# A change to a kernel

A Trainium2 kernel in Tile for eight cores. Each change is traced through the code before it is run; then its result is given, and at the end why.

## The reference

~~~python
import jax, jax.numpy as jnp
from jax import lax
import numpy as np
D_MODEL = 1024
BATCH = 1
SEQ = 512
DEPTH = 1
N_META = 16
N_HEADS = 16
HEAD_DIM = 64
D_ATTN = N_HEADS * HEAD_DIM
D_CONV = D_MODEL
CONV_WIDTH = 31
D_FF = 4 * D_MODEL
Q_BLOCK = 128
RMS_EPS = 1e-6
LN_EPS = 1e-5
PART_SIZES = [D_ATTN, D_ATTN, D_ATTN, N_HEADS, 2 * D_CONV, D_MODEL, D_MODEL]
PART_OFFSETS = [int(o) for o in np.cumsum([0] + PART_SIZES)]
N_IN = PART_OFFSETS[-1]
kernel_name = "fox_conformer_parallel_gated_hybrid"
def rms_norm(x, g):
    xf = x.astype(jnp.float32)
    y = xf * lax.rsqrt(jnp.mean(xf * xf, axis=-1, keepdims=True) + RMS_EPS)
    return (y * g.astype(jnp.float32)).astype(x.dtype)
def layer_norm(x, g, b):
    xf = x.astype(jnp.float32)
    mu = jnp.mean(xf, axis=-1, keepdims=True)
    xc = xf - mu
    var = jnp.mean(xc * xc, axis=-1, keepdims=True)
    y = xc * lax.rsqrt(var + LN_EPS) * g.astype(jnp.float32) + b.astype(jnp.float32)
    return y.astype(x.dtype)
def forgetting_attention(q, k, v, fg_logit):
    T = q.shape[1]
    scale = HEAD_DIM ** -0.5
    log_f = jax.nn.log_sigmoid(fg_logit.astype(jnp.float32))
    cum = jnp.transpose(jnp.cumsum(log_f, axis=1), (0, 2, 1))
    starts = [0] + list(range(N_META, T, Q_BLOCK))
    ends = starts[1:] + [T]
    outs = []
    for q0, q1 in zip(starts, ends):
        s = jnp.einsum('bqhd,bkhd->bhqk', q[:, q0:q1], k[:, :q1]).astype(jnp.float32) * scale
        s = s + cum[:, :, q0:q1, None] - cum[:, :, None, :q1]
        causal = jnp.arange(q0, q1)[:, None] >= jnp.arange(q1)[None, :]
        s = jnp.where(causal, s, -jnp.inf)
        p = jax.nn.softmax(s, axis=-1).astype(v.dtype)
        outs.append(jnp.einsum('bhqk,bkhd->bqhd', p, v[:, :q1]))
    return jnp.concatenate(outs, axis=1)
def causal_depthwise_conv(u, w, b):
    C = u.shape[-1]
    y = lax.conv_general_dilated(
        u, w[:, None, :].astype(u.dtype), window_strides=(1,),
        padding=((CONV_WIDTH - 1, 0),), dimension_numbers=('NWC', 'WIO', 'NWC'),
        feature_group_count=C)
    return y + b.astype(u.dtype)
def setup_float32(seed: int = 0) -> dict:
    key = jax.random.key(0)
    ks = jax.random.split(key, 20)
    nrm = lambda k, shape, fan_in: jax.random.normal(k, shape, jnp.float32) * (fan_in ** -0.5)
    gain = lambda k, shape: 1.0 + 0.02 * jax.random.normal(k, shape, jnp.float32)
    small = lambda k, shape: 0.02 * jax.random.normal(k, shape, jnp.float32)
    return {
        "x": jax.random.normal(ks[0], (BATCH, SEQ, D_MODEL), jnp.float32),
        "meta_tokens": jax.random.normal(ks[1], (N_META, D_MODEL), jnp.float32),
        "norm_mix_gain": gain(ks[2], (DEPTH, D_MODEL)),
        "w_in": nrm(ks[3], (DEPTH, D_MODEL, N_IN), D_MODEL),
        "b_forget": jax.random.uniform(ks[4], (DEPTH, N_HEADS), jnp.float32, 1.0, 6.0),
        "w_attn_out": nrm(ks[5], (DEPTH, D_ATTN, D_MODEL), D_ATTN),
        "b_glu": small(ks[6], (DEPTH, 2 * D_CONV)),
        "conv_dw_w": nrm(ks[7], (DEPTH, CONV_WIDTH, D_CONV), CONV_WIDTH),
        "conv_dw_b": small(ks[8], (DEPTH, D_CONV)),
        "conv_ln_gain": gain(ks[9], (DEPTH, D_CONV)),
        "conv_ln_bias": small(ks[10], (DEPTH, D_CONV)),
        "w_conv_out": nrm(ks[11], (DEPTH, D_CONV, D_MODEL), D_CONV),
        "b_conv_out": small(ks[12], (DEPTH, D_MODEL)),
        "w_out": nrm(ks[13], (DEPTH, D_MODEL, D_MODEL), D_MODEL),
        "norm_mlp_gain": gain(ks[14], (DEPTH, D_MODEL)),
        "w_mlp_up": nrm(ks[15], (DEPTH, D_MODEL, D_FF), D_MODEL),
        "w_mlp_down": nrm(ks[16], (DEPTH, D_FF, D_MODEL), D_FF),
        "final_norm_gain": gain(ks[17], (D_MODEL,)),
    }
def reference_float32(x, meta_tokens, norm_mix_gain, w_in, b_forget, w_attn_out, b_glu,
              conv_dw_w, conv_dw_b, conv_ln_gain, conv_ln_bias, w_conv_out, b_conv_out,
              w_out, norm_mlp_gain, w_mlp_up, w_mlp_down, final_norm_gain):
    B = x.shape[0]
    meta = jnp.broadcast_to(meta_tokens[None].astype(x.dtype), (B, N_META, D_MODEL))
    h_res = jnp.concatenate([meta, x], axis=1)
    T = h_res.shape[1]
    o = PART_OFFSETS
    for l in range(DEPTH):
        hn = rms_norm(h_res, norm_mix_gain[l])
        w_l = w_in[l]
        part = lambda i: hn @ w_l[:, o[i]:o[i + 1]]
        q = part(0).reshape(B, T, N_HEADS, HEAD_DIM)
        k = part(1).reshape(B, T, N_HEADS, HEAD_DIM)
        v = part(2).reshape(B, T, N_HEADS, HEAD_DIM)
        fg = part(3) + b_forget[l]
        glu_in = part(4) + b_glu[l]
        gate_attn = jax.nn.sigmoid(part(5))
        gate_conv = jax.nn.sigmoid(part(6))
        a = forgetting_attention(q, k, v, fg).reshape(B, T, D_ATTN) @ w_attn_out[l]
        u = glu_in[..., :D_CONV] * jax.nn.sigmoid(glu_in[..., D_CONV:])
        c = causal_depthwise_conv(u, conv_dw_w[l], conv_dw_b[l])
        c = jax.nn.silu(layer_norm(c, conv_ln_gain[l], conv_ln_bias[l]))
        c = c @ w_conv_out[l] + b_conv_out[l]
        h_res = h_res + (gate_attn * a + gate_conv * c) @ w_out[l]
        hn = rms_norm(h_res, norm_mlp_gain[l])
        h_res = h_res + jnp.square(jax.nn.relu(hn @ w_mlp_up[l])) @ w_mlp_down[l]
    y = rms_norm(h_res, final_norm_gain)
    return y[:, N_META:]
_drawn_inputs = setup_float32
def setup_float32(seed=0):
    import zlib
    import numpy as np
    out = dict(_drawn_inputs(seed))
    spreads = {}
    factors = {'norm_mix_gain': 5.721,
     'b_glu': 7.921,
     'conv_dw_b': 14.712,
     'conv_ln_gain': 27.247,
     'conv_ln_bias': 27.649,
     'b_conv_out': 19.56,
     'norm_mlp_gain': 8.851,
     'final_norm_gain': 8.203}
    for name, (base, spread) in spreads.items():
        noise = np.random.default_rng([zlib.crc32(name.encode()), seed]).standard_normal(out[name].shape)
        drawn = base * np.exp(spread * noise) if base else spread * noise
        out[name] = __import__('jax').numpy.asarray(drawn.astype(out[name].dtype))
    for name, factor in factors.items():
        out[name] = (out[name] * factor).astype(out[name].dtype)
    return out
def setup_inputs():
    return {k: jnp.asarray(v).astype(jnp.bfloat16) for k, v in setup_float32(0).items()}
def reference(**inputs):
    out = reference_float32(**{k: v.astype(jnp.float32) for k, v in inputs.items()})
    return jax.tree.map(lambda v: v.astype(jnp.bfloat16), out)
~~~

## The kernel

This version passes the check below. Parts that the changes do not touch are left out, as marked.

~~~python
import contextlib
from concourse import mybir
import concourse.bass as bass
import concourse.tile as tile
BF = mybir.dt.bfloat16
F32 = mybir.dt.float32
ACT = mybir.ActivationFunctionType
OP = mybir.AluOpType
AX = mybir.AxisListType
C8 = ("core_a", "core_b", "hbm")
G = [list(range(8))]
NEG = -1.0e30
def input_shard_spec():
    return {
        "w_mlp_up": (None, None, C8),
        "w_mlp_down": (None, C8, None),
        "conv_dw_w": (None, None, C8),
        "conv_dw_b": (None, C8),
        "b_forget": (None, C8),
    }
def kernel(tc, ins, outs):
    nc = tc.nc
    out = outs[0][0]
    P = 128
    x = ins["x"][0]
    w_in = ins["w_in"][0]
    E = mybir.EngineType
# ... lines 28 to 34 stand in the diff
            return pp.tile(shape, dt, name="ps", tag="ps")
        xt = [T([P, 1024], BF, f"xt{i}") for i in range(4)]
        xm = T([16, 1024], BF, "xm")
# ... lines 38 to 53 stand in the diff
            t = T([P, 8, n], BF, name)
            nc.sync.dma_start(out=t[:], in_=wr[:, :, bass.ds(col, n)])
            return t
        wvf = T([P, 8, 130], BF, "wvf")
        nc.sync.dma_start(out=wvf[:, :, 0:128], in_=wr[:, :, bass.ds(pid * 128 + 2048, 128)])
        nc.sync.dma_start(out=wvf[:, :, 128:130], in_=wr[:, :, bass.ds(pid * 2 + 3072, 2)])
        wgb = wload("wgb", pid * 128 + 4112)
        wga = wload("wga", pid * 128 + 3088)
        nc.sync.dma_start(out=sv2[32:34, :],
                          in_=ins["b_glu"][0].rearrange("(a c) -> a c", a=2)[:, bass.ds(pid * 128, 128)])
        wk = wload("wk", pid * 128 + 1024)
        nc.sync.dma_start(out=sv2[0:8, :], in_=rows("norm_mlp_gain"))
        nc.sync.dma_start(out=sv2[8:16, :], in_=rows("conv_ln_gain"))
# ... lines 67 to 73 stand in the diff
            nc.sync.dma_start(out=xo[t * 16:(t + 1) * 16, :], in_=x[bass.ds(pid * 16 + t * 128, 16), :])
        class Big:
            def __init__(self, name, src, kk, n):
                self.t = T([P, kk, n], BF, name)
                v = src.rearrange("(k p) n -> p k n", p=P)
                self.todo = [(self.t[:, k, c:c + 512], v[:, k, c:c + 512]) for k in range(kk) for c in range(0, n, 512)]
            def go(self, n=99):
                for _ in range(min(n, len(self.todo))):
                    o, i_ = self.todo.pop(0)
                    nc.sync.dma_start(out=o, in_=i_)
        Wao = Big("wao", ins["w_attn_out"][0], 8, 1024)
        Wco = Big("wco", ins["w_conv_out"][0], 8, 1024)
        Wup = Big("wup", ins["w_mlp_up"][0], 8, 512)
# ... lines 87 to 104 stand in the diff
            inc = cc.remote_dma_broadcast_einops(dst, src, remote_sem=sem, **kw)
            cc.wait_inc(sem, inc, acquire=[dst])
        A2A = dict(rearrange="R p S f -> S p R f")
        identf = T([P, P], F32, "identf")
        nc.gpsimd.memset(identf[:], 0.0)
        nc.gpsimd.affine_select(out=identf[:], in_=identf[:], compare_op=OP.not_equal, fill=1.0, base=0,
                                pattern=[[-1, P]], channel_multiplier=1)
        zer = T([P, 528], BF, "zer")
        nc.vector.memset(zer[:], 0.0)
        ones = T([P, P], BF, "ones")
        nc.vector.memset(ones[:], 1.0)
        onesf = T([P, P], F32, "onesf")
        nc.vector.memset(onesf[:], 1.0)
        ident = T([P, P], BF, "ident")
        nc.vector.tensor_copy(ident[:], identf[:])
        mh = T([P, 5], F32, "mh")
        nc.vector.memset(mh[:], -0.5)
        ss = T([P, 5], F32, "ss")
        nc.vector.memset(ss[:], 1.0)
        rs = T([P, 5], F32, "rs")
        junk = T([P, 1024], BF, "junk")
# ... lines 126 to 138 stand in the diff
        nc.vector.memset(prf[:, 4, :], 0.0)
        epsc = T([P, 1], F32, "epsc")
        nc.vector.memset(epsc[:], 1e-6)
        nc.scalar.activation(out=junk[:, 0:1], in_=onesf[:, 0:1], func=ACT.Sqrt)
# ... lines 143 to 164 stand in the diff
                                    base=2 - f, pattern=[[-4, 9], [1, 4]], channel_multiplier=1)
        nc.gpsimd.affine_select(out=sel[:, :, 36:37], in_=sel[:, :, 36:37], compare_op=OP.not_equal, fill=1.0,
# ... lines 167 to 179 stand in the diff
                nc.tensor.matmul(wu[:], lhsT=zer[:, 0:P], rhs=zer[:, 0:512], start=True, stop=True)
        warm(6)
        def sumsq(i, n, t, eng):
            if eng == "a":
                nc.scalar.activation(out=junk[0:n, :], in_=t[:], func=ACT.Square, accum_out=ss[0:n, i:i + 1])
            else:
                nc.vector.scalar_tensor_tensor(out=junk2[0:n, :], in0=t[:], scalar=1.0, in1=t[:], op0=OP.mult,
                                               op1=OP.mult, accum_out=ss[0:n, i:i + 1])
        hn = T([P, 8, 528], BF, "hn")
        misc = PS([P, 288], BF)
        psm = misc[:, 0:128].rearrange("p (k q) -> p k q", q=16)
        svp = misc[:, 128:136]
        wsp = PS([P, 4, 37])
        pst = [[PS([P, 4, 256], BF) for _ in range(2)] for _ in range(2)]
        def tr(i):
            for k in range(8):
                nc.tensor.transpose(pst[i // 2][k // 4][:, k % 4, (i % 2) * 128:(i % 2) * 128 + 128],
                                    xt[i][:, k * 128:(k + 1) * 128], ident[:])
# ... lines 198 to 236 stand in the diff
                                    in1=wS[:, g, 0:36].unsqueeze(2).to_broadcast([P, 36, 32]), op=OP.mult)
        nc.scalar.activation(out=rs[:], in_=ss[:], func=ACT.Sqrt, bias=epsc[:], scale=1.0 / 1024)
        nc.vector.reciprocal(rs[:], rs[:])
        nc.scalar.activation(out=junk[:, 0:1], in_=onesf[:, 0:1], func=ACT.Exp)
        for g in range(4):
            mkband(g)
        def proj(w, meta=None):
            a = PS([P, 512])
            for k in range(8):
                nc.tensor.matmul(a[:], lhsT=w[:, k], rhs=hn[:, k, 16:528], start=(k == 0), stop=(k == 7))
            if meta is not None:
                for k in range(8):
                    nc.tensor.matmul(meta, lhsT=w[:, k], rhs=hn[:, k, 0:16], start=(k == 0), stop=(k == 7))
            return a
        v1 = PS([P, 3, 130])
        v2 = PS([P, 2, 130])
        for i in range(5):
            o = v1[:, i, :] if i < 3 else v2[:, i - 3, :]
            c0 = 16 + i * 128 if i < 4 else 0
            for k in range(8):
                nc.tensor.matmul(o, lhsT=hn[:, k, c0:c0 + 128], rhs=wvf[:, k, :], start=(k == 0), stop=(k == 7))
        mt = PS([P, 6, 16])
# ... lines 259 to 270 left out
        vparts = ((v1[:], 128, 0, 3), (v2[:, 0:1, :], 128, 3, 4), (v2[0:16, 1:2, :], 16, 4, 5))
        for (src, n, i0, i1) in vparts:
# ... lines 273 to 281 left out
        nc.scalar.activation(out=junk[:, 0:1], in_=mh[:, 0:1], func=ACT.Exp)
        gm = proj(wgb, mt[:, 1, :])
        R = T([P, 528], F32, "R")
        rp = PS([P, 512])
        for i in range(5):
            n = 128 if i < 4 else 16
            o = rp[:, i * 128:(i + 1) * 128] if i < 4 else mt[:, 3, :]
            for e in range(2):
                nc.tensor.matmul(o, lhsT=ones[:], rhs=rd[:, e, i, 0:n], start=(e == 0), stop=(e == 1))
        nc.vector.tensor_copy(R[:, 16:528], rp[:])
        nc.vector.tensor_copy(R[:, 0:16], mt[:, 3, :])
        svp2 = PS([P, 34], BF)
        nc.tensor.transpose(svp2[:], sv2[:], ident[0:34, 0:34])
        svc = T([P, 34], F32, "svc")
        nc.vector.tensor_copy(svc[:], svp2[:])
        g_mlp, ln_g, ln_b, b_co = (svc[:, 8 * j:8 * j + 8] for j in range(4))
# ... lines 298 to 300 left out
        gbs = T([P, 528], F32, "gbs")
        gt = T([P, 528], F32, "gt")
        ga_s = T([P, 528], F32, "ga_s")
# ... lines 304 to 312 stand in the diff
        nc.vector.tensor_scalar(out=nlf[:, 4, :], in0=nlf[:, 4, :], scalar1=m16[:], scalar2=None, op0=OP.mult)
        nc.vector.tensor_copy(prf[:, 0, :], nlf[:, 4, :])
        for i in range(3):
            nc.vector.tensor_tensor(out=prf[:, i + 1, :], in0=prf[:, i, :], in1=nlf[:, i, :], op=OP.add)
        am = proj(wga, mt[:, 2, :])
        nc.vector.tensor_tensor(out=ga_s[:, 16:528], in0=am[:], in1=R[:, 16:528], op=OP.mult)
        nc.vector.tensor_tensor(out=ga_s[:, 0:16], in0=mt[:, 2, :], in1=R[:, 0:16], op=OP.mult)
        nc.vector.tensor_scalar(out=ga_s[:], in0=ga_s[:], scalar1=bga, scalar2=None, op0=OP.add)
        nc.vector.scalar_tensor_tensor(out=ub[:, :, 4:136].rearrange("p f m -> p m f"),
                                       in0=gt[:].rearrange("p (m f) -> p m f", f=4), scalar=1.0,
                                       in1=ga_s[:].rearrange("p (m f) -> p m f", f=4), op0=OP.add, op1=OP.mult)
# ... lines 324 to 326 left out
        Wao.go()
        Wco.go(10)
        km = proj(wk, mt[:, 0, :])
# ... lines 330 to 335 stand in the diff
        for s_ in range(3):
            for h in range(2):
                nc.vector.tensor_copy(hlp[:, :, CR[h] + s_], res[:, :, h])
            if s_ < 2:
                for h in range(2):
                    nc.vector.tensor_tensor(out=res[:, :, h], in0=res[:, :, h], in1=hlp[:, :, CR[h] + s_],
                                            op=OP.subtract)
        for h in range(2):
# ... lines 344 to 369 stand in the diff
            nc.tensor.matmul(r1[:, i * 128:(i + 1) * 128], lhsT=hlp[:, i, :], rhs=ident[:], start=True, stop=True)
        nc.tensor.matmul(r2[:], lhsT=hlp[:, 4, :], rhs=ident[:, 0:16], start=True, stop=True)
        for h in range(2):
# ... lines 373 to 381 stand in the diff
                    nc.tensor.matmul(cv[:, g % 2, :], lhsT=band[:, g, dl * 4:dl * 4 + 4, :].rearrange("p f c -> p (f c)"),
                                     rhs=U[:, g, dl:dl + 128], start=(dl == 0), stop=(dl == 8))
            for g in (2 * gp, 2 * gp + 1):
# ... lines 385 to 453 stand in the diff
                                    in1=rc[:, h, :].unsqueeze(2).to_broadcast([P, 4, 64]), op=OP.mult)
        def bc(a):
# ... lines 456 to 463 stand in the diff
        mu = T([P, 64], F32, "mu")
        nc.vector.tensor_scalar(out=mu[:], in0=mus[:], scalar1=1.0 / 1024, scalar2=None, op0=OP.mult)
        xc = T([P, 8, 64], F32, "xc")
        nc.vector.tensor_tensor(out=xc[:].rearrange("p r (w f) -> p r f w", f=4),
# ... lines 468 to 507 stand in the diff
            nc.scalar.activation(out=th[:, ks], in_=xg[:, ks], func=ACT.Tanh, scale=0.5)
        for hf in range(2):
            ks = slice(hf * 4, hf * 4 + 4)
            nc.vector.scalar_tensor_tensor(out=cs[:, ks], in0=th[:, ks], scalar=1.0, in1=xg[:, ks], op0=OP.add,
                                           op1=OP.mult)
        nc.sync.dma_start(out=hold[:], in_=aA[0:1, 0, 0:16])
        Wo.go()
        Wup.go()
        Wdn.go()
        nc.sync.dma_start(out=fgt[:], in_=ins["final_norm_gain"].rearrange("(k o f) -> k o f", k=8, o=1)
                          .to_broadcast([8, 16, P]))
        for k in range(8):
            nc.scalar.activation(out=wup[:, k, :], in_=wup[:, k, :], func=ACT.Copy, scale=g_mlp[:, k:k + 1])
        az = T([P, 8, 64], F32, "az")
        zz = T([P, 8, 64], BF, "zz")
        cz = T([P, 8, 64], F32, "cz")
        def own(w, src, mm0):
            o = PS([P, 4, 64])
            for m in range(4):
                for k in range(8):
                    nc.tensor.matmul(o[:, m, :], lhsT=w[:, k, (mm0 + m) * 128:(mm0 + m + 1) * 128], rhs=src[:, k, :],
                                     start=(k == 0), stop=(k == 7))
            return o
        nc.scalar.activation(out=junk[:, 0:1], in_=ss[:, 0:1], func=ACT.Sqrt)
# ... lines 532 to 544 stand in the diff
        for hf, co in enumerate(cos):
            ms = slice(hf * 4, hf * 4 + 4)
            nc.vector.tensor_tensor(out=gc2[:, ms, :], in0=gc2[:, ms, :], in1=co[:], op=OP.mult)
            nc.vector.tensor_tensor(out=zz[:, ms, :], in0=cz[:, ms, :], in1=gc2[:, ms, :], op=OP.add)
        ho = PS([P, 8, 64])
        for hf in range(2):
            for m in range(8):
                for k in range(hf * 4, hf * 4 + 4):
                    nc.tensor.matmul(ho[:, m, :], lhsT=wo[:, k, m * 128:(m + 1) * 128], rhs=zz[:, k, :],
                                     start=(k == 0 and m == 0), stop=(k == 7), skip_group_check=True)
        warm(6)
        hb = [T([P, 8, 16], BF, f"hb{t}") for t in range(4)]
        hk = [T([P, 8, 16], F32, f"hk{t}") for t in range(4)]
        for dst in (hb, hk):
            for t in range(4):
                ts_ = slice(t * 16, t * 16 + 16)
                nc.vector.scalar_tensor_tensor(out=dst[t][:], in0=ho[:, :, ts_], scalar=0.5, in1=xoT[:, :, ts_],
# ... lines 562 to 569 stand in the diff
            nc.gpsimd.tensor_copy(selt[:, d, d * 16:(d + 1) * 16], id16[:])
        bsel = T([P, P], F32, "bsel")
        nc.vector.tensor_copy(bsel[:].rearrange("p (d q) -> p d q", q=16), id16[:].unsqueeze(1).to_broadcast([P, 8, 16]))
# ... lines 573 to 576 left out
        def up(t):
            u = PS([P, 4, P])
# ... lines 579 to 585 left out
        def down(t):
            part = T([P, 1024], BF, f"part{t}")
            cuts = (0, 512, 1024) if t < 3 else (0, 512, 768, 1024)
            for n_, (c0, c1) in enumerate(zip(cuts, cuts[1:])):
                y = PS([P, 512])
                for m in range(4):
                    nc.tensor.matmul(y[:, 0:c1 - c0], lhsT=ff[t][:, m, :], rhs=wdn[:, m, c0:c1], start=(m == 0),
                                     stop=(m == 3))
                if n_ % 2 == 0:
                    nc.vector.tensor_copy(part[:, c0:c1], y[:, 0:c1 - c0])
                else:
                    nc.scalar.copy(part[:, c0:c1], y[:, 0:c1 - c0])
            send(rec[t][:], part[:], rearrange="R (S q) d -> S (R q) d")
# ... lines 599 to 606 stand in the diff
        hQ = T([P, 4, P], F32, "hQ")
        def hstat2():
            msp = PS([P, 4])
            nc.tensor.matmul(msp[:], lhsT=bsel[:], rhs=hs_[:], start=True, stop=True)
            ms = T([P, 4], F32, "ms")
            nc.vector.tensor_scalar(out=ms[:], in0=msp[:], scalar1=1.0 / 1024, scalar2=1e-6, op0=OP.mult, op1=OP.add)
            nc.vector.reciprocal(r2_[:], ms[:])
            nc.vector.tensor_tensor(out=hQ[:], in0=hN[:], in1=ms[:].unsqueeze(2).to_broadcast([P, 4, P]), op=OP.mult)
        yf = [T([P, P], F32, f"yf{t}") for t in range(4)]
        fr = [T([P, 1], F32, f"fr{t}") for t in range(4)]
        def fin1(t):
            fin = PS([P, P])
            nc.tensor.matmul(fin[:], lhsT=identf[:], rhs=hQ[:, t, :], start=True, stop=False)
            for d in range(8):
                nc.tensor.matmul(fin[:], lhsT=selt[:, d, :], rhs=rec[t][:, d * 128:(d + 1) * 128], start=False,
                                 stop=(d == 7))
            fs = T([P, 1], F32, f"fs{t}")
            nc.scalar.activation(out=junk[:, 0:P], in_=fin[:], func=ACT.Square, scale=r2_[:, t:t + 1], accum_out=fs[:])
# ... lines 625 to 654 left out
~~~

## The check

Each version is built for the chip and then run in the instruction-level simulator with its race detector on. The run must end, and the outputs must be finite and agree with the reference within bounds. A version can fail by a data race, a semaphore race, a deadlock, NaN or inf, wrong values, a read of memory that it has not written, or a refusal by the build. The simulator fills memory that was never written with NaN and refuses most reads of bytes that still belong to an earlier tile. Tile gives a tile its slot at its first write; tiles of one tag take their slots in the order in which the code first writes them, while other ready work may be reordered; a deadlock over slots is found when the kernel is built.

## Change 1, to the kernel above

~~~diff
--- before.py
+++ after.py
@@ -28,7 +28,8 @@
     with tc.sbuf_pool(name="sb", bufs=1) as sb, tc.psum_pool(name="ps", bufs=8) as pp, \
             tc.manual_schedule(engines={E.PE, E.DVE, E.Activation, E.Pool}), contextlib.ExitStack() as stack:
         SHARE = {"part0": "xt0", "part1": "xt1", "part2": "xt2", "part3": "xt3", "az": "wk", "cz": "wq", "hN": "wgb",
-                 "hT": "wga", "selt": "xm", "xg": "gbs", "xc": "ga_s", "th": "gt", "hQ": "wvf", "gc2": "ggs0"}
+                 "hT": "wga", "selt": "xm", "xg": "gbs", "xc": "ga_s", "th": "gt", "hQ": "wvf", "gc2": "ggs0",
+                 "PTa0": "xt0", "PTa1": "xt1", "PTb0": "xt2", "PTb1": "xt3"}
         def T(shape, dt, name):
             return sb.tile(shape, dt, name=name, tag=SHARE.get(name, name))
         def PS(shape, dt=F32):
@@ -38,16 +39,15 @@
         sv = T([8, P], BF, "sv")
         sv2 = T([34, P], BF, "sv2")
         dwr = T([32, P], BF, "dwr")
-        for i in range(4):
+        for i in range(2):
             nc.sync.dma_start(out=xt[i][:], in_=x[i * 128:(i + 1) * 128, :])
         def rows(name):
             return ins[name][0].rearrange("(k p) -> k p", p=P)
         nc.scalar.dma_start(out=sv[:], in_=rows("norm_mix_gain"))
+        for i in range(2, 4):
+            nc.scalar.dma_start(out=xt[i][:], in_=x[i * 128:(i + 1) * 128, :])
         nc.scalar.dma_start(out=xm[:], in_=ins["meta_tokens"][:, :])
         bfg = T([P, 2], BF, "bfg")
-        nc.scalar.dma_start(out=bfg[:], in_=ins["b_forget"][0:1, :].to_broadcast([P, 2]))
-        nc.scalar.dma_start(out=dwr[0:31, :], in_=ins["conv_dw_w"][0])
-        nc.scalar.dma_start(out=dwr[31:32, :], in_=ins["conv_dw_b"][:, :])
         pid = nc.sync.partition_id()
         wr = w_in.rearrange("(k p) n -> p k n", p=P)
         def wload(name, col, n=128):
@@ -67,7 +67,7 @@
         nc.sync.dma_start(out=sv2[16:24, :], in_=rows("conv_ln_bias"))
         nc.sync.dma_start(out=sv2[24:32, :], in_=rows("b_conv_out"))
         wq = wload("wq", pid * 128)
-        wg = wload("wg", pid * 256 + 5136, 256)
+        wg = [wload("wg0", pid * 128 + 5136)]
         xo = T([64, 1024], BF, "xo")
         xv = x.rearrange("(t r q) d -> t r q d", r=8, q=16)
         for t in range(4):
@@ -87,18 +87,19 @@
         Wo = Big("wo", ins["w_out"][0], 8, 1024)
         Wdn = Big("wdn", ins["w_mlp_down"][0], 4, 1024)
         wao, wco, wup, wo, wdn = (b.t for b in (Wao, Wco, Wup, Wo, Wdn))
-        Wao.go(12)
+        Wao.go(8)
+        wg.append(wload("wg1", pid * 128 + 6160))
+        Wao.go(4)
         fgt = T([P, P], BF, "fgt")
         cA = T([P, 8, 64], BF, "cA")
-        gA = T([P, 16, 64], BF, "gA")
+        gA = [T([P, 8, 64], BF, f"gA{n}") for n in range(2)]
         aA = T([P, 8, 64], BF, "aA")
         HN = [T([P, 8, 8, 16], BF, f"HN{t}") for t in range(4)]
         rec = [T([P, 1024], BF, f"rec{t}") for t in range(4)]
         Y = [T([P, 8, P], BF, f"Y{t}") for t in range(4)]
         HNd = [h[:].rearrange("p r k q -> p r (k q)") for h in HN]
-        gAd = gA[:].rearrange("p (s a) f -> p s (a f)", a=2)
-        cc = stack.enter_context(tc.collective(replica_groups=G, sems=15, shared_outs=[
-            cA[:], gAd, aA[:]] + HNd + [r[:] for r in rec] + [y[:] for y in Y]))
+        cc = stack.enter_context(tc.collective(replica_groups=G, sems=16, shared_outs=[
+            cA[:], gA[0][:], gA[1][:], aA[:]] + HNd + [r[:] for r in rec] + [y[:] for y in Y]))
         sems = iter(cc.sems)
         def send(dst, src, **kw):
             sem = next(sems)
@@ -126,13 +127,8 @@
         junk2 = T([P, 1024], BF, "junk2")
         ub = T([P, 4, 136], BF, "ub")
         nc.vector.memset(ub[:, :, 0:4], 0.0)
-        vb = T([P, 5, 2, 128], BF, "vb")
-        nc.vector.memset(vb[:, 4], 0.0)
-        nc.vector.memset(vb[:, 0:4, :, 64:66], 1.0)
-        nc.vector.memset(vb[0:16, 4, :, 64:66], 1.0)
-        pt4 = [T([P, 512], BF, f"pt{h}4") for h in range(2)]
-        for t in pt4:
-            nc.vector.memset(t[:], 0.0)
+        vb = T([P, 4, 2, 66], BF, "vb")
+        nc.vector.memset(vb[:, :, :, 64:66], 1.0)
         z = T([P, 5, 2], F32, "z")
         nc.vector.memset(z[:], 0.0)
         prf = T([P, 5, 2], F32, "prf")
@@ -143,22 +139,21 @@
         kz = T([P, 2, 528], BF, "kz")
         qz = T([P, 2, 512], BF, "qz")
         CR = (64, 0)
-        MR = (96, 32)
         trif = T([P, P], F32, "trif")
         nc.gpsimd.affine_select(out=trif[:], in_=onesf[:], compare_op=OP.is_ge, fill=0.0, base=0,
                                 pattern=[[1, P]], channel_multiplier=-1)
         maskn = T([P, P], BF, "maskn")
         nc.gpsimd.affine_select(out=maskn[:], in_=zer[:, 0:P], compare_op=OP.is_ge, fill=NEG, base=0,
                                 pattern=[[-1, P]], channel_multiplier=1)
-        maskt = T([P, P], BF, "maskt")
-        nc.gpsimd.affine_select(out=maskt[:], in_=zer[:, 0:P], compare_op=OP.is_ge, fill=NEG, base=0,
-                                pattern=[[1, P]], channel_multiplier=-1)
         i32 = T([P, 32], BF, "i32")
         nc.vector.tensor_copy(i32[0:32, :], identf[0:32, 0:32])
         nc.vector.tensor_copy(i32[32:64, :], identf[32:64, 32:64])
         nc.vector.tensor_copy(i32[64:96, :], identf[64:96, 64:96])
         nc.vector.tensor_copy(i32[96:128, :], identf[96:128, 96:128])
         sel = T([32, 4, 37], BF, "sel")
+        nc.gpsimd.dma_start(out=dwr[0:31, :], in_=ins["conv_dw_w"][0])
+        nc.gpsimd.dma_start(out=dwr[31:32, :], in_=ins["conv_dw_b"][:, :])
+        nc.gpsimd.dma_start(out=bfg[:], in_=ins["b_forget"][0:1, :].to_broadcast([P, 2]))
         nc.gpsimd.memset(sel[:], 0.0)
         for f in range(4):
             nc.gpsimd.affine_select(out=sel[0:31, f, 0:36], in_=sel[0:31, f, 0:36], compare_op=OP.not_equal, fill=0.5,
@@ -167,13 +162,21 @@
                                 base=-31, pattern=[[0, 4], [0, 1]], channel_multiplier=1)
         nc.gpsimd.memset(kz[:], 0.0)
         nc.gpsimd.memset(qz[:], 0.0)
+        for h in range(2):
+            nc.gpsimd.memset(qz[CR[h]:CR[h] + 3, h, :], 1.0)
         hlp = T([P, 5, P], BF, "hlp")
         nc.gpsimd.memset(hlp[:], 0.0)
-        nmp = T([P, 4, P], BF, "nmp")
-        nc.gpsimd.memset(nmp[:], 0.0)
         m16 = T([P, 1], F32, "m16")
         nc.vector.memset(m16[:], 0.0)
         nc.vector.memset(m16[0:16, :], 1.0)
+        id16 = T([P, 16], F32, "id16")
+        nc.vector.reduce_sum(id16[:], identf[:].rearrange("p (r q) -> p q r", q=16), axis=AX.X)
+        id8 = T([P, 8], F32, "id8")
+        nc.vector.reduce_sum(id8[:], identf[:].rearrange("p (r q) -> p r q", q=16), axis=AX.X)
+        repl = T([P, 8, 16], BF, "repl")
+        nc.vector.tensor_copy(repl[:], ident[:, 0:16].unsqueeze(1).to_broadcast([P, 8, 16]))
+        vbm = T([P, 8, 66], BF, "vbm")
+        nc.vector.tensor_copy(vbm[:, :, 64:66], id8[:].unsqueeze(2).to_broadcast([P, 8, 2]))
         def warm(n):
             wu = PS([P, 512])
             for _ in range(n):
@@ -198,39 +201,35 @@
         def evac(a):
             for k in range(8):
                 o, i_ = hn[:, k, 16 + a * 256:272 + a * 256], pst[a][k // 4][:, k % 4, :]
-                if k < 4:
+                if k < 5:
                     nc.vector.tensor_scalar(out=o, in0=i_, scalar1=g_mix[:, k:k + 1], scalar2=None, op0=OP.mult)
                 else:
                     nc.scalar.activation(out=o, in_=i_, func=ACT.Copy, scale=g_mix[:, k:k + 1])
-        tr(0)
         nc.tensor.transpose(svp, sv[:], ident[0:8, 0:8])
-        sumsq(0, 128, xt[0], "d")
         g_mix = T([P, 8], F32, "g_mix")
         nc.vector.tensor_copy(g_mix[:], svp)
+        tr(0)
+        sumsq(0, 128, xt[0], "d")
         tr(1)
-        sumsq(1, 128, xt[1], "a")
         evac(0)
+        tr(2)
+        for k in range(8):
+            nc.tensor.transpose(psm[:, k, :], xm[:, k * 128:(k + 1) * 128], ident[0:16, 0:16])
+        tr(3)
         for f in range(4):
             for g in range(4):
                 nc.tensor.matmul(wsp[f * 32:(f + 1) * 32, g, :], lhsT=dwr[:].rearrange("j (c g) -> j g c", g=4)[:, g, :],
                                  rhs=sel[:, f, :], start=True, stop=True, tile_position=(0, f * 32))
-        wS = T([P, 4, 37], F32, "wS")
-        nc.vector.tensor_copy(wS[:], wsp[:])
-        for k in range(8):
-            nc.tensor.transpose(psm[:, k, :], xm[:, k * 128:(k + 1) * 128], ident[0:16, 0:16])
-        tr(2)
-        warm(1)
-        tr(3)
         warm(4)
-        sumsq(2, 128, xt[2], "d")
         evac(1)
         nc.vector.tensor_tensor(out=hn[:, :, 0:16], in0=psm, in1=g_mix[:].unsqueeze(2).to_broadcast([P, 8, 16]),
                                 op=OP.mult)
+        wS = T([P, 4, 37], F32, "wS")
+        nc.vector.tensor_copy(wS[:], wsp[:])
+        sumsq(1, 128, xt[1], "d")
+        sumsq(2, 128, xt[2], "a")
         sumsq(3, 128, xt[3], "a")
         sumsq(4, 16, xm, "d")
-        def rpow(o, i, s1, s2):
-            nc.vector.tensor_scalar(out=o, in0=i, scalar1=s1, scalar2=s2, op0=OP.mult, op1=OP.add)
-            nc.gpsimd.tensor_tensor(out=o, in0=o, in1=mh[0:o.shape[0], 0:o.shape[1]], op=OP.pow)
         band = T([P, 4, 36, 32], BF, "band")
         def mkband(g):
             nc.gpsimd.tensor_tensor(out=band[:, g], in0=i32[:].unsqueeze(1).to_broadcast([P, 36, 32]),
@@ -304,9 +303,12 @@
         nc.vector.tensor_tensor(out=gbs[:, 16:528], in0=gm[:], in1=R[:, 16:528], op=OP.mult)
         nc.vector.tensor_tensor(out=gbs[:, 0:16], in0=mt[:, 1, :], in1=R[:, 0:16], op=OP.mult)
         nc.scalar.activation(out=gt[:], in_=gbs[:], func=ACT.Tanh, bias=bgb2[:], scale=0.5)
-        for h in range(2):
-            nc.scalar.activation(out=qz[CR[h]:CR[h] + 3, h, :], in_=zer[CR[h]:CR[h] + 3, 0:512], func=ACT.Copy, bias=1.0)
-            nc.scalar.activation(out=kz[MR[h]:MR[h] + 1, h, :], in_=zer[MR[h]:MR[h] + 1, :], func=ACT.Copy, bias=1.0)
+        for i in range(4):
+            src = v1[:, i, 0:128] if i < 3 else v2[:, 0, 0:128]
+            nc.scalar.activation(out=vb[:, i, :, 0:64], in_=src.rearrange("p (h d) -> p h d", h=2), func=ACT.Copy,
+                                 scale=rs[:, i:i + 1])
+        vmb = T([P, 128], BF, "vmb")
+        nc.scalar.activation(out=vmb[:], in_=v2[:, 1, 0:128], func=ACT.Copy, scale=rs[:, 4:5])
         nlf = T([P, 5, 2], F32, "nlf")
         nc.vector.scalar_tensor_tensor(out=nlf[:], in0=z[:], scalar=0.0, in1=e1[:], op0=OP.min, op1=OP.subtract)
         nc.vector.tensor_scalar(out=nlf[:], in0=nlf[:], scalar1=-1.0, scalar2=None, op0=OP.mult)
@@ -330,6 +332,14 @@
         ncp = PS([P, 5, 2])
         nc.tensor.matmul(ncp[:], lhsT=trif[:], rhs=nlf[:], start=True, stop=False)
         nc.tensor.matmul(ncp[:], lhsT=onesf[:], rhs=prf[:], start=False, stop=True)
+        vmp = PS([P, P])
+        nc.tensor.matmul(vmp[:], lhsT=repl[:].rearrange("p u m -> p (u m)"), rhs=vmb[:], start=True, stop=True)
+        vm = T([P, 128], F32, "vm")
+        nc.scalar.copy(vm[:], vmp[:])
+        nc.gpsimd.tensor_tensor(out=vbm[:].rearrange("p (h i) d -> p h i d", h=2)[:, :, :, 0:64],
+                                in0=vm[:].rearrange("p (h d) -> p h d", h=2).unsqueeze(2).to_broadcast([P, 2, 4, 64]),
+                                in1=id8[:].rearrange("p (h i) -> p h i", h=2).unsqueeze(3).to_broadcast([P, 2, 4, 64]),
+                                op=OP.mult)
         qm = proj(wq)
         res = T([P, 5, 2], F32, "res")
         nc.vector.tensor_copy(res[:], ncp[:])
@@ -344,26 +354,19 @@
             hs = slice(h * 64, h * 64 + 64)
             nc.vector.tensor_tensor(out=kz[hs, h, 16:528], in0=km[hs, :], in1=R[hs, 16:528], op=OP.mult)
             nc.vector.tensor_tensor(out=kz[hs, h, 0:16], in0=mt[hs, 0, :], in1=R[hs, 0:16], op=OP.mult)
-        for h in range(2):
-            hs = slice(h * 64, h * 64 + 64)
             nc.vector.scalar_tensor_tensor(out=qz[hs, h, :], in0=qm[hs, :], scalar=0.125, in1=R[hs, 16:528],
                                            op0=OP.mult, op1=OP.mult)
-        for (src, n, i0, i1) in vparts:
-            nc.vector.tensor_tensor(out=vb[0:n, i0:i1, :, 0:64],
-                                    in0=src[:, :, 0:128].rearrange("p i (h d) -> p i h d", h=2),
-                                    in1=rs[0:n, i0:i1].unsqueeze(2).unsqueeze(3).to_broadcast([n, i1 - i0, 2, 64]),
-                                    op=OP.mult)
         def perm(ap):
             return ap.rearrange("p (t r q) -> p t r q", r=8, q=16)
         def perm_out(ap):
             return ap.rearrange("p r (t q) -> p t r q", q=16)
-        gg = T([P, 8, 2, 64], BF, "gg")
+        gg = [T([P, 8, 64], BF, f"gg{n}") for n in range(2)]
         ggs = [T([P, 512], F32, f"ggs{n}") for n in range(2)]
         def gate(n_):
-            g = proj(wg[:, :, n_ * 128:(n_ + 1) * 128])
+            g = proj(wg[n_])
             nc.vector.tensor_tensor(out=ggs[n_][:], in0=g[:], in1=R[:, 16:528], op=OP.mult)
-            nc.scalar.activation(out=gg[:, :, n_, :].rearrange("p r (t q) -> p t r q", q=16), in_=perm(ggs[n_][:]),
-                                 func=ACT.Tanh, scale=0.5)
+            nc.scalar.activation(out=perm_out(gg[n_][:]), in_=perm(ggs[n_][:]), func=ACT.Tanh, scale=0.5)
+            send(gA[n_][:], gg[n_][:], **A2A)
         r1 = PS([P, 512])
         r2 = PS([P, 16])
         for i in range(4):
@@ -373,9 +376,9 @@
             rr = slice(CR[h], CR[h] + 3)
             nc.scalar.copy(kz[rr, h, 16:528], r1[rr, :])
             nc.scalar.copy(kz[rr, h, 0:16], r2[rr, :])
-        gate(0)
         cvs = T([P, 4, 8, 16], BF, "cvs")
-        for gp in range(2):
+        cft = T([P, 4, 8, 16], BF, "cft")
+        def conv(gp):
             cv = PS([P, 2, P])
             for g in (2 * gp, 2 * gp + 1):
                 for dl in range(9):
@@ -385,69 +388,50 @@
                 nc.scalar.activation(out=cvs[:, g].rearrange("p r (t m) -> p t r m", m=4),
                                      in_=cv[:, g % 2, :].rearrange("p (t r m) -> p t r m", r=8, m=4), func=ACT.Identity,
                                      bias=wS[:, g, 36:37])
-        cft = T([P, 4, 8, 16], BF, "cft")
-        for f in range(4):
-            (nc.sync if f < 2 else nc.gpsimd).dma_start(out=cft[:, f], in_=cvs[f * 32:(f + 1) * 32].rearrange("c g r w -> c g (r w)"))
-        Wco.go()
-        mx = T([P, 8], F32, "mx")
-        mmx = T([P, 8], F32, "mmx")
-        sm = PS([P, 8, 16])
-        nm = T([P, 8], F32, "nm")
-        for h in range(2):
-            for i in range(4):
-                n = (i + 1) * 128
-                c = h * 4 + i
-                q = qz[:, h, i * 128:(i + 1) * 128]
+        nmx = T([P, 2, 5], F32, "nmx")
+        pq = T([P, 8, 528], BF, "pq")
+        pm = T([P, 8, 16], BF, "pm")
+        PTa = [T([P, 1024], BF, f"PTa{h}") for h in range(2)]
+        PTb = [T([P, 512], BF, f"PTb{h}") for h in range(2)]
+        def scores(h, i):
+            q = qz[:, h, i * 128:(i + 1) * 128]
+            n = 144 + i * 128
+            cuts = ((0, n),) if i < 3 else ((0, 272), (272, 528))
+            ss_ = []
+            for (a, b) in cuts:
                 s = PS([P, 512])
-                nc.tensor.matmul(s[:, 0:n], lhsT=q, rhs=kz[:, h, 16:16 + n], start=True, stop=False)
-                nc.tensor.matmul(s[:, n - 128:n], lhsT=ident[:], rhs=maskn[:], start=False, stop=True)
-                nc.tensor.matmul(sm[:, c, :], lhsT=q, rhs=kz[:, h, 0:16], start=True, stop=True)
-                nc.vector.reduce_max(mx[:, c:c + 1], s[:, 0:n], axis=AX.X)
-        nc.vector.reduce_max(mmx[:], sm[:], axis=AX.X)
-        nc.vector.tensor_tensor(out=nm[:], in0=mx[:], in1=mmx[:], op=OP.max)
-        for h in range(2):
-            nc.vector.tensor_scalar(out=nmp[:, :, MR[h]], in0=nm[:, h * 4:h * 4 + 4], scalar1=-1.0, scalar2=None,
-                                    op0=OP.mult)
-        g1 = proj(wg[:, :, 128:256])
-        mrs = [PS([P, 512]) for _ in range(2)]
-        for m_ in mrs:
-            for i in range(4):
-                nc.tensor.matmul(m_[:, i * 128:(i + 1) * 128], lhsT=nmp[:, i, :], rhs=ident[:], start=True, stop=True)
-        nc.scalar.copy(qz[96:97, 0, :], mrs[0][96:97, :])
-        nc.vector.tensor_copy(qz[32:33, 1, :], mrs[1][32:33, :])
-        nc.vector.tensor_tensor(out=ggs[1][:], in0=g1[:], in1=R[:, 16:528], op=OP.mult)
-        cT = T([P, 8, 4, 16], BF, "cT")
-        nc.scalar.copy(cT[:].rearrange("p r f w -> p f r w"), cft[:])
-        send(cA[:], cT[:].rearrange("p r f w -> p r (f w)"), **A2A)
-        hold = T([1, 16], BF, "hold")
-        nc.sync.dma_start(out=hold[:], in_=cT[0:1, 0, 0, :])
-        Wo.go(12)
-        xop = PS([P, 8, 64], BF)
-        for k in range(8):
-            nc.tensor.transpose(xop[:, k, :], xo[:, k * 128:(k + 1) * 128], ident[0:64, 0:64])
-        pts = [[], []]
-        def st(h, js):
-            for j in js:
-                kk, c0, q0 = (128, 16 + j * 128, j * 128) if j < 4 else (16, 0, 0)
-                n = 512 - q0
-                s = PS([P, 512])
-                nc.tensor.matmul(s[:, 0:n], lhsT=kz[:, h, c0:c0 + 128], rhs=qz[:, h, q0:512], start=True,
-                                 stop=(j == 4))
-                if j < 4:
-                    nc.tensor.matmul(s[:, 0:128], lhsT=ident[:], rhs=maskt[:], start=False, stop=True)
-                t = T([P, n], BF, f"pt{h}{j}") if j < 4 else pt4[h]
-                nc.scalar.activation(out=t[0:kk, :], in_=s[0:kk, 0:n], func=ACT.Exp)
-                pts[h].append((j, kk, q0, t))
+                last = b == n
+                nc.tensor.matmul(s[:, 0:b - a], lhsT=q, rhs=kz[:, h, a:b], start=True, stop=not last)
+                if last:
+                    nc.tensor.matmul(s[:, b - a - 128:b - a], lhsT=ident[:], rhs=maskn[:], start=False, stop=True)
+                ss_.append((s, a, b))
+            for n_, (s, a, b) in enumerate(ss_):
+                c = i + n_
+                nc.vector.tensor_reduce(out=nmx[:, h, c:c + 1], in_=s[:, 0:b - a], axis=AX.X, op=OP.max, negate=True)
+            if i == 3:
+                nc.vector.tensor_tensor(out=nmx[:, h, 3:4], in0=nmx[:, h, 3:4], in1=nmx[:, h, 4:5], op=OP.min)
+            if h == 1 and i == 0:
+                nc.scalar.activation(out=pm[:, 4, :], in_=s[:, 0:16], func=ACT.Exp, bias=nmx[:, h, i:i + 1])
+            for (s, a, b) in ss_:
+                nc.scalar.activation(out=pq[:, h * 4 + i, a:b], in_=s[:, 0:b - a], func=ACT.Exp, bias=nmx[:, h, i:i + 1])
+        def tposed(h, i, j):
+            return PTa[h][:, (512 if i == 2 else 0) + j * 128:][:, 0:128] if i > 1 else \
+                PTb[h][:, (256 if i == 0 else 0) + j * 128:][:, 0:128]
+        def tpos(h, i, tp, off):
+            for j in range(i + 1):
+                nc.tensor.transpose(tp[:, off + j * 128:off + (j + 1) * 128], pq[:, h * 4 + i, 16 + j * 128:144 + j * 128],
+                                    ident[:])
         an = T([P, 4, P], BF, "an")
         rc = T([P, 2, 4], F32, "rc")
-        def pv(h):
-            o = PS([P, 4, 66])
+        ptm = T([P, P], BF, "ptm")
+        def pv(h, o, i):
+            for j in range(i + 1):
+                nc.tensor.matmul(o[:, i, :], lhsT=tposed(h, i, j), rhs=vb[:, j, h, :], start=(i == 3 and j == 0),
+                                 stop=False, skip_group_check=True)
+        def pvm(h, o):
             for i in range(4):
-                use = [e for e in pts[h] if e[0] == 4 or e[0] <= i]
-                for n_, (j, kk, q0, t) in enumerate(use):
-                    nc.tensor.matmul(o[:, i, :], lhsT=t[:, i * 128 - q0:i * 128 - q0 + 128], rhs=vb[:, j, h, 0:66],
-                                     start=(n_ == 0), stop=(n_ == len(use) - 1))
-            return o
+                nc.tensor.matmul(o[:, i, :], lhsT=ptm[:], rhs=vbm[:, h * 4 + i, :], start=False, stop=(i == 3),
+                                 skip_group_check=True)
         def pvn(h, o):
             nc.vector.reciprocal(rc[:, h, :], o[:, :, 64])
             nc.vector.tensor_tensor(out=an[:, :, h * 64:(h + 1) * 64], in0=o[:, :, 0:64],
@@ -456,8 +440,57 @@
             return a.unsqueeze(1).to_broadcast([P, 8, 64])
         def bcf(a):
             return a.unsqueeze(2).to_broadcast([P, 8, 64])
-        st(0, (4, 0, 1, 2, 3))
-        st(1, (4, 0))
+        for i in (3, 2, 1, 0):
+            scores(0, i)
+        nc.gpsimd.tensor_copy(pm[:, 0:4, :], pq[:, 0:4, 0:16])
+        conv(0)
+        for i in (3, 2, 1, 0):
+            scores(1, i)
+            if i == 1:
+                nc.gpsimd.tensor_copy(pm[:, 5:8, :], pq[:, 5:8, 0:16])
+        conv(1)
+        for f in range(4):
+            (nc.sync if f < 2 else nc.gpsimd).dma_start(out=cft[:, f], in_=cvs[f * 32:(f + 1) * 32].rearrange("c g r w -> c g (r w)"))
+        Wco.go()
+        os_ = [PS([P, 4, 66]) for _ in range(2)]
+        for h in range(2):
+            ta = PS([P, 1024], BF)
+            tpos(h, 3, ta, 0)
+            nc.vector.tensor_copy(PTa[h][:, 0:512], ta[:, 0:512])
+            tpos(h, 2, ta, 512)
+            nc.scalar.copy(PTa[h][:, 512:896], ta[:, 512:896])
+            tb = PS([P, 1024], BF)
+            tpos(h, 1, tb, 0)
+            tpos(h, 0, tb, 256)
+            if h == 1:
+                nc.tensor.transpose(tb[:, 512:640], pm[:].rearrange("p u m -> p (u m)"), ident[:])
+            nc.vector.tensor_copy(PTb[h][:, 0:384], tb[:, 0:384])
+            if h == 1:
+                nc.scalar.copy(ptm[:], tb[:, 512:640])
+            for i in (3, 2, 1, 0):
+                pv(h, os_[h], i)
+        for h in range(2):
+            pvm(h, os_[h])
+        cT = T([P, 8, 4, 16], BF, "cT")
+        nc.vector.tensor_copy(cT[:].rearrange("p r f w -> p f r w"), cft[:])
+        send(cA[:], cT[:].rearrange("p r f w -> p r (f w)"), **A2A)
+        hold = T([1, 16], BF, "hold")
+        nc.sync.dma_start(out=hold[:], in_=cT[0:1, 0, 0, :])
+        Wo.go(12)
+        for h in range(2):
+            pvn(h, os_[h])
+        atp = PS([P, 512], BF)
+        for i in range(4):
+            nc.tensor.transpose(atp[:, i * 128:(i + 1) * 128], an[:, i, :], ident[:])
+        aT = T([P, 8, 64], BF, "aT")
+        nc.vector.tensor_copy(perm_out(aT[:]), perm(atp[:]))
+        send(aA[:], aT[:], **A2A)
+        gate(0)
+        xop = PS([P, 8, 64], BF)
+        for k in range(8):
+            nc.tensor.transpose(xop[:, k, :], xo[:, k * 128:(k + 1) * 128], ident[0:64, 0:64])
+        xoT = T([P, 8, 64], F32, "xoT")
+        nc.scalar.copy(xoT[:], xop[:])
         mus = PS([P, 64])
         for k in range(8):
             nc.tensor.matmul(mus[:], lhsT=ones[:], rhs=cA[:, k, :], start=(k == 0), stop=(k == 7))
@@ -468,40 +501,22 @@
                                 in0=cA[:].rearrange("p r (f w) -> p r f w", f=4),
                                 in1=mu[:].rearrange("p (f w) -> p f w", f=4).unsqueeze(1).to_broadcast([P, 8, 4, 16]),
                                 op=OP.subtract)
-        st(1, (1, 2, 3))
-        nc.scalar.activation(out=gg[:, :, 1, :].rearrange("p r (t q) -> p t r q", q=16), in_=perm(ggs[1][:]),
-                             func=ACT.Tanh, scale=0.5)
-        xoT = T([P, 8, 64], F32, "xoT")
-        nc.scalar.copy(xoT[:], xop[:])
-        o0 = pv(0)
         sq = T([P, 8, 64], BF, "sq")
-        nc.vector.tensor_tensor(out=sq[:], in0=xc[:], in1=xc[:], op=OP.mult)
+        nc.scalar.activation(out=sq[:], in_=xc[:], func=ACT.Square)
         xg = T([P, 8, 64], F32, "xg")
-        nc.gpsimd.tensor_tensor(out=xg[:], in0=xc[:], in1=bcf(ln_g), op=OP.mult)
-        pvn(0, o0)
-        o1 = pv(1)
-        pvn(1, o1)
-        vs = PS([64, 1])
+        nc.vector.tensor_tensor(out=xg[:], in0=xc[:], in1=bcf(ln_g), op=OP.mult)
+        rvb = PS([P, 64])
         for k in range(8):
-            nc.tensor.matmul(vs[:], lhsT=sq[:, k, :], rhs=ones[:, 0:1], start=(k == 0), stop=(k == 7))
-        rv = T([64, 1], F32, "rv")
-        rpow(rv[:], vs[:], 1.0 / 1024, 1e-5)
-        atp = PS([P, 512], BF)
-        for i in range(4):
-            nc.tensor.transpose(atp[:, i * 128:(i + 1) * 128], an[:, i, :], ident[:])
-        aT = T([P, 8, 64], BF, "aT")
-        nc.vector.tensor_copy(perm_out(aT[:]), perm(atp[:]))
-        send(aA[:], aT[:], **A2A)
-        rvd = T([64, 64], F32, "rvd")
-        nc.vector.tensor_scalar(out=rvd[:], in0=identf[0:64, 0:64], scalar1=rv[:], scalar2=None, op0=OP.mult)
-        rvb = PS([P, 64])
-        nc.tensor.matmul(rvb[:], lhsT=onesf[0:64, :], rhs=rvd[:], start=True, stop=True)
-        send(gAd, gg[:].rearrange("p s a f -> p s (a f)"), **A2A)
+            nc.tensor.matmul(rvb[:], lhsT=ones[:], rhs=sq[:, k, :], start=(k == 0), stop=(k == 7))
+        rv = T([P, 64], F32, "rv")
+        nc.vector.tensor_scalar(out=rv[:], in0=rvb[:], scalar1=1.0 / 1024, scalar2=1e-5, op0=OP.mult, op1=OP.add)
+        nc.gpsimd.tensor_tensor(out=rv[:], in0=rv[:], in1=mh[:, 0:1].to_broadcast([P, 64]), op=OP.pow)
+        gate(1)
         th = T([P, 8, 64], F32, "th")
         cs = T([P, 8, 64], BF, "cs")
         for hf in range(2):
             ks = slice(hf * 4, hf * 4 + 4)
-            nc.vector.tensor_tensor(out=xg[:, ks], in0=xg[:, ks], in1=rvb[:].unsqueeze(1).to_broadcast([P, 4, 64]),
+            nc.vector.tensor_tensor(out=xg[:, ks], in0=xg[:, ks], in1=rv[:].unsqueeze(1).to_broadcast([P, 4, 64]),
                                     op=OP.mult)
             nc.vector.tensor_tensor(out=xg[:, ks], in0=xg[:, ks], in1=ln_b[:, ks].unsqueeze(2).to_broadcast([P, 4, 64]),
                                     op=OP.add)
@@ -532,13 +547,13 @@
         warm(6)
         aos = [own(wao, aA, hf * 4) for hf in range(2)]
         gc2 = T([P, 8, 64], F32, "gc2")
-        nc.vector.tensor_scalar(out=gc2[:], in0=gA[:, 8:16, :], scalar1=1.0, scalar2=0.5, op0=OP.add, op1=OP.mult)
+        nc.vector.tensor_scalar(out=gc2[:], in0=gA[1][:], scalar1=1.0, scalar2=0.5, op0=OP.add, op1=OP.mult)
         b2 = T([P, 8], F32, "b2")
         nc.vector.tensor_scalar(out=b2[:], in0=b_co, scalar1=2.0, scalar2=None, op0=OP.mult)
         nc.vector.tensor_tensor(out=cz[:], in0=gc2[:], in1=bcf(b2[:]), op=OP.mult)
         for hf, ao in enumerate(aos):
             ms = slice(hf * 4, hf * 4 + 4)
-            nc.vector.scalar_tensor_tensor(out=az[:, ms, :], in0=gA[:, ms, :], scalar=1.0, in1=ao[:], op0=OP.add,
+            nc.vector.scalar_tensor_tensor(out=az[:, ms, :], in0=gA[0][:, ms, :], scalar=1.0, in1=ao[:], op0=OP.add,
                                            op1=OP.mult)
             nc.vector.tensor_tensor(out=cz[:, ms, :], in0=cz[:, ms, :], in1=az[:, ms, :], op=OP.add)
         cos = [own(wco, cs, hf * 4) for hf in range(2)]
@@ -562,8 +577,6 @@
                                                op0=OP.mult, op1=OP.add)
                 if dst is hb:
                     send(HNd[t], hb[t][:].rearrange("p k q -> p (k q)"), repeat="R p f -> S p R f")
-        id16 = T([P, 16], F32, "id16")
-        nc.vector.reduce_sum(id16[:], identf[:].rearrange("p (r q) -> p q r", q=16), axis=AX.X)
         selt = T([P, 8, P], BF, "selt")
         nc.gpsimd.memset(selt[:], 0.0)
         for d in range(8):
@@ -599,8 +612,7 @@
         def hstat1():
             hp = PS([P, 4, P])
             for t in range(4):
-                nc.tensor.matmul(hp[:, t, :], lhsT=hk[t][:].rearrange("p k q -> p (k q)"), rhs=identf[:], start=True,
-                                 stop=True)
+                nc.tensor.transpose(hp[:, t, :], hk[t][:].rearrange("p k q -> p (k q)"), identf[:])
             nc.vector.tensor_copy(hN[:], hp[:])
             for t in range(4):
                 nc.scalar.activation(out=junk[:, 0:P], in_=hN[:, t, :], func=ACT.Square, accum_out=hs_[:, t:t + 1])
~~~

### Trace

1. Hunks, in order.
   - Tags: PTa0, PTa1, PTb0 and PTb1 join the xt0..xt3 tags.
   - Loads: xt[2..3] move to the scalar queue; dwr and bfg move to gpsimd.
   - Weights and collectives: wg splits into two [P,8,128] tiles, gA into two [P,8,64] tiles, and sems goes from 15 to 16.
   - vb becomes [P,4,2,66]; pt4, maskt, nmp and MR go.
   - qz's one-rows, id16, id8, repl and vbm are set up early.
   - The transpose/evac order changes and rpow goes.
   - vb and the new vmb are filled by ACT; vmp, vm and vbm are new.
   - scores, tpos, pv and pvm replace the transposed scores of `st`.
   - The conv becomes a function; the layer norm variance is formed as [P,64].
   - hstat1 uses `nc.tensor.transpose`.

2. Does the semaphore iterator run out? The printed sends are gA[0], gA[1], cA, aA, HNd ×4 and rec ×4, which makes 12. The four Y outputs in shared_outs bring the count to 16 = `sems=16`. The old count was 3+12 = 15, so the constant follows the split. In `send(gA[n_][:], gg[n_][:], **A2A)`, gg[n] is [P,8,64], the same shape as the aT/aA pair.

3. Do the weight columns agree? Offsets are 0, 1024, 2048, 3072, 3088, 5136, 6160. wg0 reads at 5136 and wg1 at 6160, each plus pid·128. The old load used pid·256+5136 and 256 columns, but its rows were sharded differently. Is the old reading a disagreement?

4. Correction to step 3's doubt: line 48 on, which includes `wr`, shows only a view of w_in. The old load at pid·256 from a w_in in natural column order would take both halves from one gate, and the old gAd view `"p (s a) f -> p s (a f)"` put sender s's two blocks at 2s and 2s+1, so gA[:,0:8] was exactly the attention gate. The new form gives core pid channels 128·pid of each gate, and receiver gA[n] row r holds channels r·128. `gA[0][:, ms, :]` and `gA[1][:]` read the attention and convolution gates, consistent with the reference.

5. Is anything read before it is written in the early part? g_mix is assigned after the svp transpose and before `evac(0)` is called. evac(0) follows tr(0) and tr(1); evac(1) follows tr(2) and tr(3). The psm transposes come before the hn meta multiply. dwr's two DMAs and sel's fills precede the wsp matmuls, wS is copied before `mkband`, and bfg is written by gpsimd. PSUM at this point holds misc, four pst tiles, wsp and one wu: seven tiles, against `bufs=8`.

6. Do the v tiles hold slots too long? v1 and v2 are last read by the ACT copies after the Tanh of gbs. Before those reads PE writes mt, gm, rp and svp2, all visible and six with v1 and v2, plus whatever lines 259 to 270 hold, which are left out. The old code held v1 and v2 past qm, longer, so pressure falls. ACT's wait for gbs needs gm, rp and DVE, all earlier in PE order: no cycle.

7. Is the meta value path right? v2[:,1,:] has all 128 rows from `c0 = 0`, and rs[:,4] has finite rows above 16 because ss is memset to 1. repl[k,u,m] = ident[k,m], so vmp[(u m),d] = vmb[m,d]; rows 16 and up meet finite zeros. id8[p,r] is 1 where p//16 = r, so vbm[(u m),c,:] is v[m] only for u = c, and columns 64:66 carry id8 for the denominator. The gpsimd operands are vm, id8 and vbm, all SBUF; ACT evacuates vmp. That satisfies the Trainium skill's PSUM page, which bars GpSimd from PSUM.

8. scores by hand.
   - i=0: n=144, one cut; the mask lands on columns 16:144.
   - i=2: n=400, mask at 272:400.
   - i=3: cuts (0,272) and (272,528); the second is 256 wide, mask at 128:256, which is keys 400:528.
   - maskn keeps q−k ≥ 0: causal.
   - c = 3 and 4 for i=3, then the min of the negated maxima goes into slot 3; i=2,1,0 use their own slots. Bias nmx[:,h,i] is the negated maximum of every allowed key, meta included.

   The largest s tile is 1600 bytes, inside a bank. The rows `qz[CR[h]:CR[h]+3,h]` are 1.0 at starts 64 and 0, disjoint from hs. kz there gets r1 and r2 after hlp is filled. MR rows vanish on both sides and stay zero.

9. Is pq or pm read unwritten? For j ≤ i, tpos reads up to 144+i·128 = n, and the exp wrote 0:n. pm 0:4 comes from h=0. At h=1 the Pool copy runs after i=1, when pq 5, 6 and 7 exist; pm 4 is written by ACT at i=0 from the one s tile. All eight blocks exist before `tb[:, 512:640]`.

10. PT layout. i=3 uses PTa 0:512, i=2 uses 512:896, i=1 uses PTb 0:256, i=0 uses 256:384. Copies write 0:512, 512:896 and 0:384: exact. Tags: xt's last reads (tr, sumsq) precede PTa; part0 is written in `down`, long after pv's reads. ta's first half is read by DVE while PE next writes the second half of that bank. Could that collide? Tile serialises any same-bank pair of two engines within one tile, so PE waits on the DVE copy; the ACT and DVE reads of tb are ordered likewise.

11. Accumulation in os_[h]: 4·66·4 = 1056 bytes, one bank. `start=(i == 3 and j == 0)` is the first matmul issued there, clearing the bits of the whole bank. The i=2,1,0 groups use disjoint columns and overwrite on clear bits; pvm adds with start False. The Trainium skill's PSUM page names this exact idiom: first_mm only on the first matmul in that bank. ta, tb and os_ occupy different slots, so no transpose clears these bits.

12. Slots and waits there: each s is released by its DVE reduce and ACT exp; the reduce waits on earlier PE work, and the exp also on `nmx` from DVE. The peak is two os_ tiles plus ta and tb pairs and draining cv tiles, within eight. The Pool queue has vbm, the pm copies, then the cvs DMAs, each behind producers that need no later Pool work. conv(1) precedes the cft DMAs, cft precedes cT, and cT precedes `hold`.

13. Layer norm: `ones[:]` against sq gives the channel sum on every partition; rv = (sum/1024+1e-5)^−0.5 on Pool from SBUF rv, DVE having evacuated rvb. xg multiplies by rv broadcast [P,4,64], as intended. xg, xc and th reuse gbs, ga_s and gt after their final reads.

14. hstat1: fp32 transposes into a [P,4,128] F32 bank, output dtype equal to input, with identf. id16 now exists well before selt and bsel.

15. Space: pq adds 8448, vbm 1056, vm 512, and repl, vmb, ptm, pm and rv 256 each; removed are the pt tiles at 7168, vb's 1504, nmp's 1024, maskt and rvd. Net growth is about 1 KiB, small.

16. Removed names: rpow, MR, pt4, maskt, nmp, mx and vs have no printed use left. Lines 625 to 654 are left out and may hold more, unseen.

17. Weighing: no printed line gives a fault. The riskiest access is pv's shared bank with start only at i=3; pv's order `for i in (3, 2, 1, 0)` with that start flag closes it. The forecast is that the run ends with matching values.

Verdict before the run: it passes the check (chance of passing: 80 in 100).

### Result

The version passed the check.

## Why change 1 passed

A near version gave wrong values:

~~~text
AssertionError: relative error 9.116828e-01 > 2e-2
assert 0.9116828188506365 < 0.02
~~~

From that version to this one:

~~~diff
--- before.py
+++ after.py
@@ -68,5 +68,5 @@
         nc.sync.dma_start(out=sv2[24:32, :], in_=rows("b_conv_out"))
         wq = wload("wq", pid * 128)
-        wg = wload("wg", pid * 256 + 5136, 256)
+        wg = [wload("wg0", pid * 128 + 5136)]
         xo = T([64, 1024], BF, "xo")
         xv = x.rearrange("(t r q) d -> t r q d", r=8, q=16)
@@ -88,5 +88,7 @@
         Wdn = Big("wdn", ins["w_mlp_down"][0], 4, 1024)
         wao, wco, wup, wo, wdn = (b.t for b in (Wao, Wco, Wup, Wo, Wdn))
-        Wao.go(12)
+        Wao.go(8)
+        wg.append(wload("wg1", pid * 128 + 6160))
+        Wao.go(4)
         fgt = T([P, P], BF, "fgt")
         cA = T([P, 8, 64], BF, "cA")
@@ -362,5 +364,5 @@
         ggs = [T([P, 512], F32, f"ggs{n}") for n in range(2)]
         def gate(n_):
-            g = proj(wg[:, :, n_ * 128:(n_ + 1) * 128])
+            g = proj(wg[n_])
             nc.vector.tensor_tensor(out=ggs[n_][:], in0=g[:], in1=R[:, 16:528], op=OP.mult)
             nc.scalar.activation(out=perm_out(gg[n_][:]), in_=perm(ggs[n_][:]), func=ACT.Tanh, scale=0.5)
~~~

It holds because each core's gate weights now match the layout of the split receive buffers. `send(gA[n_][:], gg[n_][:], **A2A)` puts sender s's n-th block in row s of `gA[n]`, and the readers take `gA[0]` as the attention gate and `gA[1]` as the convolution gate. So core s must compute channels from 128·s of both gates. `wload("wg0", pid * 128 + 5136)` and `wload("wg1", pid * 128 + 6160)` do that.

The near version kept `wload("wg", pid * 256 + 5136, 256)`. Core 0's second half starts at column 5264, attention channel 128, and lands in row 0 of `gA[1]`, read as convolution channel 0. Core 4's first half starts at 6160, convolution channel 0, and lands in row 4 of `gA[0]`. Of sixteen blocks only two are right: core 0's first, and core 7's second (7056 = 6160 + 896). Every value is finite, so the message is only `relative error 9.116828e-01 > 2e-2`.

In the kernel before the change, `"p (s a) f -> p s (a f)"` placed sender s's halves at rows 2s and 2s+1, which fitted the 256-column load. The deciding rule comes from the code.

On a chip. No chip run of this version is shown, and a pass in the simulator leaves that open.

The trace in hindsight. The forecast was right. Step 4 decided it: it paired the old load with the old `gAd` view and the new offsets with `gA[0]` and `gA[1]`, the fault the near run shows. Step 3 is false in "its rows were sharded differently": `w_in` is absent from `input_shard_spec`, so each core slices one whole matrix; the difference is column assignment, 256 consecutive columns against 128 from each gate. Step 4 replaced that reading. Recounts hold elsewhere: 16 semaphores, 1056 bytes, and 7168 bytes of removed pt tiles. Step 8's 1600 bytes is the largest part of an `s` tile that is written (400 fp32 columns); the tile itself, `PS([P, 512])`, is 2048 bytes, exactly one bank, so its conclusion stands. Step 17 names `pv`'s shared bank as riskiest, while the near failure sat in the gate columns. Step 12 asserts its slot peak without a full count; the pass settles that for the build. Steps 6 and 16 leave unprinted lines open, settled by the pass.

To carry over. When a combined all-to-all buffer is split into one buffer per part, work out for the first, a middle and the last sender which weight columns land in each row, and check that the weight load was changed along with the receive layout.
